# A change to a kernel

A Trainium2 kernel in raw Bass. Each change is traced through the code before it is run; then its result is given, and at the end why.

## The inputs

From the reference program:

~~~python
D_MODEL = 1024
BATCH = 1
SEQ = 512
DEPTH = 2
GRID_W = 64
MIX_WIDTH = 2 * D_MODEL
FOURIER_WIDTH = MIX_WIDTH // 2
N_FOURIER_GROUPS = 4
FOURIER_GROUP = FOURIER_WIDTH // N_FOURIER_GROUPS
ATTN_WIDTH = MIX_WIDTH - FOURIER_WIDTH
HEAD_DIM = 128
N_Q_HEADS = ATTN_WIDTH // HEAD_DIM
N_KV_HEADS = 2
Q_PER_KV = N_Q_HEADS // N_KV_HEADS
KV_WIDTH = N_KV_HEADS * HEAD_DIM
Q_BLOCK = 128
ROPE_THETA = 10000.0
ROPE_AXIS_DIM = HEAD_DIM // 2
RNN_WIDTH = MIX_WIDTH
N_RNN_BLOCKS = 16
RNN_BLOCK = RNN_WIDTH // N_RNN_BLOCKS
CONV_WIDTH = 4
CONV_LEFT = 2
RG_LRU_C = 8.0
NORM_EPS = 1e-6
EVEN_IN_WIDTH = 2 * FOURIER_WIDTH + ATTN_WIDTH + 2 * KV_WIDTH + ATTN_WIDTH
EVEN_SPLITS = (FOURIER_WIDTH,
               2 * FOURIER_WIDTH,
               2 * FOURIER_WIDTH + ATTN_WIDTH,
               2 * FOURIER_WIDTH + ATTN_WIDTH + KV_WIDTH,
               2 * FOURIER_WIDTH + ATTN_WIDTH + 2 * KV_WIDTH)
DEPTH_2 = 1
CHUNK = 64
EPS = 1e-6
GDN_HEADS = 8
GDN_DK = 128
def setup_inputs(seed=0):
    out = dict(first_inputs(seed))
    for name, value in second_inputs(seed + 1).items():
        if name != "x":
            out[name + "_2"] = value
    return out
def setup_inputs(seed=0):
    import zlib
    import numpy as np
    out = dict(_drawn_inputs(seed))
    spreads = {}
    factors = {'q_gain': 8.0,
     'k_gain': 4.675,
     'gate_a_b': 8.0,
     'gate_x_b': 5.785,
     'gdn_out_norm_w_2': 3.96,
     'hgrn_out_norm_w_2': 2.722,
     'norm_xattn_w_2': 5.196,
     'norm_mem_w_2': 5.15,
     'router_group_b_2': 64.0,
     'router_expert_b_2': 30.743,
     'final_norm_w_2': 7.628,
     'norm_ffn_w_2': 8.0}
    for name, (base, spread) in spreads.items():
        noise = np.random.default_rng([zlib.crc32(name.encode()), seed]).standard_normal(out[name].shape)
        drawn = base * np.exp(spread * noise) if base else spread * noise
        out[name] = jnp.asarray(drawn.astype(out[name].dtype))
    for name, factor in factors.items():
        out[name] = (out[name] * factor).astype(out[name].dtype)
    return out
~~~

## The kernel

This version passes the check below. Parts that the changes do not touch are left out, as marked.

~~~python
from contextlib import ExitStack
import numpy as np
import concourse.bass as bass
from concourse import mybir
F32 = mybir.dt.float32
F32R = mybir.dt.float32r
I32 = mybir.dt.int32
U32 = mybir.dt.uint32
ACT = mybir.ActivationFunctionType
ALU = mybir.AluOpType
AX = mybir.AxisListType
P = 128
SEQ = 512
NT = SEQ // P
D = 1024
KD = D // P
HD = 128
EPS = 1e-6
BIG = 1e30
GROUPS, GROUP = 4, 256
NQ, NKV = 8, 2
# ... lines 22 to 26 left out
MEM = 256
# ... lines 28 to 31 left out
BLK = 64
# ... lines 33 to 36 left out
SPL = 2
# ... lines 38 to 42 left out
    half = GROUP // 2
# ... lines 44 to 46 left out
    half = SEQ // 2
# ... lines 48 to 51 left out
    col = (s % grid_w).astype(np.float32)[:, None] * inv[None, :]
# ... lines 53 to 76 left out
def build(nc, io):
    ctx = ExitStack()
    sems = {}
    REUSED = {
# ... lines 81 to 123 left out
        "g_cum": ("gate_done", 4 * RB),
# ... lines 125 to 133 stand in the diff
        "rt_pe": ("ab_done", 2),
# ... lines 135 to 140 left out
    def after(name, n):
        return sem(name), (REUSED[name][1] + n if name in REUSED else n)
    def sem(name):
        if name in REUSED:
            name = REUSED[name][0]
        if name not in sems:
            sems[name] = ctx.enter_context(nc.semaphore(name))
        return sems[name]
# ... lines 149 to 166 left out
    ident, m_le, m_gt, m_addT, m_addS = (masks[:, k] for k in range(5))
# ... lines 168 to 178 left out
    psum = [ctx.enter_context(nc.psum_tensor(f"bank{b}", [P, 512], F32)) for b in range(8)]
# ... lines 180 to 186 left out
    units, panels = [], []
# ... lines 188 to 196 left out
    def panel(srcs, evac, nj=4):
# ... lines 198 to 225 left out
    even_in, even_out = io["even_w_in"][0], io["even_w_out"][0]
    odd_in, odd_out = io["odd_w_in"][0], io["odd_w_out"][0]
# ... lines 228 to 230 left out
    pn = {}
# ... lines 232 to 243 left out
    OUT0 = panels[pn["odd_out"][0]]["units"][0]
# ... lines 245 to 259 left out
    resid = view("resid", 0, [P, NT, D])
    hT_hi, hT_lo = view("hT_hi", 1, [P, KD, SEQ], F32R), view("hT_lo", 2, [P, KD, SEQ], F32R)
    xs = view("xs", 3, [P, NT, D])
    prow = view("prow", 7, [P, 3, P], at=12288)
    normed = {"even": xs, "odd": view("xs_odd", 4, [P, NT, D]), "final": view("xs_final", 7, [P, NT, D]), "x": xs, "ffn": xs, "last": xs}
# ... lines 265 to 271 left out
    HC, HS = GROUP // 2, SEQ // 2
# ... lines 273 to 293 left out
    final_gain = view("final_gain", 3, [P, D])
# ... lines 295 to 323 left out
    mem_tok, mem_xs = view("mem_tok", 5, [P, MEM // P, D]), view("mem_xs", 5, [P, MEM // P, D], at=8192)
# ... lines 325 to 333 left out
    hnT = view("hnT", 4, [P, KD, SEQ])
    ffn_gain = view("ffn_gain", 7, [P, D])
# ... lines 336 to 355 left out
    weight = scratch("weight", [P, 2, NT])
# ... lines 357 to 381 left out
    picked = [view(f"picked{t}", 1 + t // 2, [P, 2, D], at=8192 * (t % 2)) for t in range(NT)]
    last_gain = view("last_gain", 4, [P, D])
    G_EVEN, G_ODD, G_MIX, G_X, G_MEM, CONV_B, LB, LAM = 0, 8, 16, 24, 32, 40, 56, 72
    CONV_W, GATE_AB, GATE_XB, CONV2 = PAR1, PAR1 + 64, PAR1 + 96, PAR2
    SS, RS, DECAY, HALF, LBC, OML, ST, SUMS = 0, 4, 8, 40, 72, 80, 96, 136
# ... lines 387 to 389 left out
    def col(c, n=1):
        return small[:, c:c + n]
# ... lines 392 to 401 left out
        def wait(self):
            self.eng.wait_ge(self.sem, self.n)
        def link(self, ins):
            self(ins)
            self.wait()
# ... lines 407 to 417 left out
    def tall_bank(p, j):
# ... lines 419 to 430 stand in the diff
            return psum[base + f // 2][:, (f % 2) * MEM:(f % 2) * MEM + MEM]
        return psum[(base + f) % 8][:]
# ... lines 433 to 435 left out
    block = ctx.enter_context(nc.Block())
# ... lines 437 to 449 stand in the diff
            if u["src"].shape[1] == KD:
                dst = dst.rearrange("p k (h n) -> p (k h) n", h=2)
            sp.dma_start(dst, u["src"]).then_inc(sem(f"raw_in{s}"), 16)
# ... lines 453 to 458 left out
        def fetch(b, e, ks, first=False):
# ... lines 460 to 480 left out
        with sp.If(n_over > 0):
# ... lines 482 to 485 left out
            sp.wait_ge(sem("y_saved"), 16 * BLOCKS)
        together(sp, 24)
        sp.wait_ge(sem("y_saved"), 16 * NE)
        y_at = y_dram[0:2 * SEQ].rearrange("(a t p) d -> p t a d", p=P, t=NT)
        for t in range(NT):
# ... lines 491 to 497 stand in the diff
        eng.wait_ge(sem(f"raw_in{n % RAW}"), 16 * (n // RAW + 1))
    @block.gpsimd
    def _(pool):
        def load(dst, src, name):
            pool.dma_start(dst, src).then_inc(sem(name), 16)
        def rows(r, k, src):
# ... lines 504 to 511 left out
        rows(CONV_B, 0, vec(io["conv_b"][0]))
        rows(LB, 0, io["hgrn_lb_2"].rearrange("l (r p) -> (l r) p", p=P))
        rows(LAM, 0, io["rglru_lambda"][0].rearrange("l (r p) -> (l r) p", p=P))
        rows(0, 1, io["conv_w"][0].rearrange("l (r p) -> (l r) p", p=P))
# ... lines 516 to 522 stand in the diff
        load(dft_c[:], io["c_dft_c"].rearrange("(k p) n -> p k n", p=P), "dft_in")
# ... lines 524 to 531 left out
        load(out_norm[:, 0], io["gdn_out_norm_w_2"].to_broadcast([P, HD]), "late_in")
# ... lines 533 to 539 stand in the diff
                load(gate_w[blk % 2][:, g], io[w][0][:, blk].rearrange("d c e -> c d e"), f"gates_in{blk % 2}")
# ... lines 541 to 548 left out
        pool.wait_ge(sem("rg_prod"), RB)
# ... lines 550 to 556 stand in the diff
        pool.wait_ge(*after("h_saved", 16))
# ... lines 558 to 579 left out
        last = panels[pn["br_b"][-1]]
        pool.wait_ge(sem("panel_done"), last["done"] + last["nj"])
        load(mem_tok[:], io["mem_2"][0].rearrange("(t p) d -> p t d", p=P), "mem_in")
        together(pool, 21)
        load(ffn_gain[:], io["norm_ffn_w_2"].to_broadcast([P, D]), "router_in")
        load(w_router[:, :, 0:NG], io["router_group_w_2"][0].rearrange("(k p) n -> p k n", p=P), "router_in")
# ... lines 586 to 592 stand in the diff
        load(hn_dram[2 * SEQ:], xs[0:1, 0], "hn_saved")
        pool.memset(xg[:], 0.0).then_inc(sem("xg_clear"), 1)
        def gather(b):
            if b:
                pool.wait_ge(sem("x_T"), b)
            pool.indirect_dma_start(out=xg[:], out_offset=None, in_=hn_dram,
                                    in_offset=bass.IndirectOffsetOnAxis(ap=tok_of[:, b:b + 1], axis=0),
                                    bounds_check=2 * SEQ, oob_is_err=False).then_inc(sem("x_rows"), 16)
# ... lines 601 to 622 left out
    def _(pe):
        stage_n = [0]
        def stage(wait=True):
# ... lines 626 to 628 left out
        def gemm(ps, act_in, feature, ntok=SEQ):
            for p in ps:
                pan = panels[p]
                if p >= 2:
                    old = panels[p - 2]
                    pe.wait_ge(sem("evac_act" if old["evac"] == "A" else "evac_dve"), old["at"] + old["nj"])
                for ui, m in enumerate(pan["units"]):
                    pe.wait_ge(sem("lo_done"), m + 1)
                    last_unit = ui == len(pan["units"]) - 1
                    wh, wl = w_hi[m % SPL], w_lo[m % SPL]
                    for j in range(pan["nj"]):
                        for k in range(4):
                            kk = 4 * ui + k
                            ah, al = act_in(kk)
                            first, last = kk == 0, last_unit and k == 3
                            if feature:
                                js = slice(j * P, j * P + P)
                                pairs = [(wh[:, k, js], ah), (wl[:, k, js], ah), (wh[:, k, js], al)]
                                out = psum[4 * (p % 2) + j][:, 0:ntok]
                            else:
                                js = slice(j * P, j * P + P)
                                pairs = [(ah[:, js], wh[:, k]), (ah[:, js], wl[:, k]), (al[:, js], wh[:, k])]
                                out = psum[4 * (p % 2) + j][:]
                            for x, (st, mv) in enumerate(pairs):
                                mm = pe.matmul(out, st, mv, start=first and x == 0, stop=last and x == 2)
                        if last_unit:
# ... lines 655 to 668 stand in the diff
            there = set()
            def f(k):
                if k not in there:
                    there.add(k)
                    pe.wait_ge(sem("norm_lo"), feat_at[name] + k + 1)
# ... lines 674 to 677 left out
        pe.transpose(psum[0][:, 0:KD], prow[0:KD, 0], ident[0:KD, 0:KD]).then_inc(sem("par_T"), 1)
# ... lines 679 to 681 left out
        stage(wait=False)
        pe.wait_ge(sem("dft_in"), 16 * 5)
        for i in range(GROUPS * NT // 2):
            g = i // (NT // 2)
            if i % 4 == 0:
                done = panels[pn["f_in"][i // 4]]
# ... lines 688 to 717 left out
        stage(wait=False)
# ... lines 719 to 721 left out
        stage(wait=False)
# ... lines 723 to 754 left out
        for i in range(n_i):
# ... lines 756 to 760 left out
            for k in range(NT):
                tr = pe.transpose(psum[4 + i % 2][:, k * P:k * P + P], probs[i % 4][:, k * P:k * P + P], ident)
            tr.then_inc(sem("at_tr"), 1)
# ... lines 764 to 767 left out
        def mix(k):
            if k < KD:
                return mixf_hi[:, k], mixf_lo[:, k]
# ... lines 771 to 777 stand in the diff
            pe.wait_ge(sem("evac_act" if old["evac"] == "A" else "evac_dve"), old["at"] + old["nj"])
            m = panels[p]["units"][0]
            pe.wait_ge(sem("lo_done"), m + 1)
            wh, wl = w_hi[m % SPL], w_lo[m % SPL]
# ... lines 782 to 788 left out
                mm.then_inc(sem("panel_done"), 1)
        def gates(blk):
            src = panels[pn["xr"][blk // 2]]
            pe.wait_ge(sem("evac_dve"), src["at"] + blk % 2 + 1)
# ... lines 793 to 805 left out
        stage(wait=False)
        def rnn_unit(o, u):
            if u == 0:
                if o == 0:
                    last = panels[pn["r_gate"][-1]]
# ... lines 811 to 826 left out
                    mm.then_inc(sem("panel_done"), 1)
# ... lines 828 to 838 left out
# ... lines 839 to 845 stand in the diff
        pe.wait_ge(sem("evac_dve"), last["at"] + last["nj"])
        for k in range(KD):
            ah, al = hT(k)
            for x, (st, mv) in enumerate(((wab_hi[:, k], ah), (wab_lo[:, k], ah), (wab_hi[:, k], al))):
                mm = pe.matmul(psum[ab_base][0:2 * HEADS], st, mv, start=k == 0 and x == 0, stop=k == KD - 1 and x == 2)
        mm.then_inc(sem("ab_done"), 1)
        for f in range(2 * HEADS):
# ... lines 853 to 855 left out
            if f == 3:
                pe.wait_ge(sem("ab_act"), 1)
                for t in range(NT):
                    tr = pe.transpose(psum[ab_base + 1][:, t * 16:t * 16 + 16], ab_rows[:, t * P:t * P + P], ident[0:16, 0:16])
# ... lines 860 to 866 left out
        for f in range(2 * HEADS):
            if f >= 4:
                pe.wait_ge(*after("l2_mul", f - 3))
            for t in range(NT):
                c = L2 + f * NT + t
                tr = pe.transpose(psum[l2_base + f % 4][:, t * P:t * P + P], col(c).to_broadcast([P, P]), ident)
# ... lines 873 to 878 left out
        def two(e, b, at, f, inc=None):
# ... lines 880 to 883 left out
        def two_T(e, b, at, f, inc=None):
# ... lines 885 to 1000 left out
        stage(wait=False)
# ... lines 1002 to 1004 left out
        last = panels[pn["i"][-1]]
# ... lines 1006 to 1045 left out
        stage(wait=False)
# ... lines 1047 to 1051 left out
        stage(wait=False)
# ... lines 1053 to 1059 stand in the diff
                    tr.then_inc(sem("norm_T"), 1)
        pe.wait_ge(sem("norm_lo"), feat_at["mem"] + KD)
# ... lines 1062 to 1065 left out
        last = panels[pn["xv"][-1]]
        pe.wait_ge(sem("evac_act"), last["at"] + last["nj"])
        norm("x")
        gemm(pn["xq"], hT_as_it_comes("x"), True)
        stage(wait=False)
        last = panels[pn["xq"][-1]]
# ... lines 1072 to 1092 left out
        for i in range(n_x):
# ... lines 1094 to 1098 left out
            for m in range(MEM // P):
                tr = pe.transpose(psum[4 + i % 2][:, m * P:m * P + P], xprobs[i % 4][:, m * P:m * P + P], ident)
            tr.then_inc(sem("xa_tr"), 1)
            if i % NT == 1 and i >= NT:
                xattend(i // NT - 1)
        xattend(XH - 1)
# ... lines 1105 to 1116 stand in the diff
        for t in range(NT):
            for k in range(KD):
                mm = pe.matmul(psum[0][:, t * R:t * R + R], hnT[:, k, t * P:t * P + P], w_router[:, k], start=k == 0, stop=k == KD - 1)
# ... lines 1120 to 1136 left out
        def rows_T(b, first=False):
            pe.wait_ge(sem("x_rows"), 16 * b + 16)
            if not first:
                pe.wait_ge(sem("x_lo"), b)
            for f in range(KD):
                rows = xg[:, 512 * (f // 4) + f % 4:512 * (f // 4) + 512:4]
                out = psum[2][:, f * BLK:f * BLK + BLK]
                if f:
                    tr = pe.transpose(out, rows, ident[0:BLK, 0:BLK])
# ... lines 1146 to 1148 left out
        def gate_up(b, first=False):
# ... lines 1150 to 1161 left out
        def acts_T(b, first=False):
# ... lines 1163 to 1170 left out
        def down(b, first=False):
# ... lines 1172 to 1208 left out
    def _(act):
        stage_n = [0]
        next_hi = [0]
        def stage(wait=True):
# ... lines 1213 to 1216 left out
        def hi_to(m_end):
            while next_hi[0] < min(m_end, len(split_of)):
                m = next_hi[0]
                n = split_of[m]
                raw_arrived(act, n)
                if m >= SPL:
                    act.wait_ge(sem(unit_free[m - SPL][0]), unit_free[m - SPL][1])
                act.activation(w_hi[m % SPL][:], raw[n % RAW][:], ACT.Copy).then_inc(sem("hi_done"), 1)
                next_hi[0] += 1
        def gemm(ps, evac, ahead=SPL):
            for x, p in enumerate(ps):
                m0 = panels[p]["units"][0]
                hi_to(m0 + 2)
                if x and evac:
                    read(ps[x - 1], x - 1, evac)
                hi_to(m0 + len(panels[p]["units"]))
            if ahead:
                hi_to(next_hi[0] + 1)
            if evac:
                read(ps[-1], len(ps) - 1, evac)
            hi_to(panels[ps[-1]]["units"][-1] + 1 + ahead)
        def read(p, x, evac):
            for j in range(panels[p]["nj"]):
                act.wait_ge(sem("panel_done"), panels[p]["done"] + j + 1)
                ins = evac(x, j, psum[4 * (p % 2) + j])
                if panels[p]["evac"] == "A":
# ... lines 1243 to 1277 stand in the diff
        for i in range(0, GROUPS * NT // 2, 2):
            act.wait_ge(sem("z_done"), i + 1)
            for dst, src in z_parts(i):
                act.activation(dst, src, ACT.Copy).then_inc(sem("z_act"), 1)
        for k, (r, n, c) in enumerate(((KD, 104 - KD, KD), (0, 128, PAR1), (0, 96, PAR2))):
            act.wait_ge(sem("par_T"), k + 2)
            act.activation(pcol(c, n), psum[5 + k][:, r:r + n], ACT.Copy).then_inc(sem("par_done"), 1)
        act.wait_ge(sem("lam_abs"), 1)
        act.activation(col(T1, 32), col(T0, 32), ACT.Exp, scale=-1.0).then_inc(sem("lam_exp"), 1)
# ... lines 1287 to 1306 left out
        stage(wait=False)
# ... lines 1308 to 1315 left out
        def evac(i):
            h, t = i // NT, i % NT
            act.wait_ge(sem("at_tr"), i + 1)
            if h >= 2:
                act.wait_ge(sem("at_av"), h - 1)
            act.activation(pT[h % 2][:, :, t * P:t * P + P], psum[4 + i % 2][:].rearrange("p (k s) -> p k s", s=P),
                           ACT.Copy).then_inc(sem("at_pT"), 1)
# ... lines 1323 to 1325 left out
        for i in range(n_i):
# ... lines 1327 to 1329 left out
            act.activation(probs[i % 4][:], psum[i % 4][:], ACT.Exp, bias=col(T0 + i % 32), scale=HD ** -0.5,
                           accum_out=col(SUMS + i)).then_inc(sem("at_exp"), 1)
# ... lines 1332 to 1336 left out
        evac(n_i - 1)
        head_hi(NQ - 2)
        head_hi(NQ - 1)
# ... lines 1340 to 1346 stand in the diff
                f = 2 * i + j
                if f >= XC:
                    act.wait_ge(sem("ix"), 2 * (f - XC) + 2)
                act.wait_ge(sem("panel_done"), tall_end(pn["xr"][i], j))
                act.activation(xc[:, f % XC], tall_bank(pn["xr"][i], j)[:], ACT.Identity, scale=pcol(CONV_W + 2 * RB + f),
                               bias=pcol(CONV_B + f)).then_inc(sem("conv_base"), 1)
        def gate_silu(i):
            for j in range(2):
                act.wait_ge(sem("panel_done"), tall_end(pn["r_gate"][i], j))
# ... lines 1356 to 1382 left out
            act.wait_ge(sem("panel_done"), tall_end(pn["r_gate"][-1]))
            act.wait_ge(sem("rg_prod"), 4 * k + 4)
            act.activation(rp_hi[:, 4 * k:4 * k + 4], rgate[:, 4 * k:4 * k + 4], ACT.Copy).then_inc(sem("rp_hi"), 1)
        first = panels[TALL]["units"][0]
# ... lines 1387 to 1414 left out
        stage(wait=False)
# ... lines 1416 to 1434 left out
        hi_to(OUT0 + 4)
        roots(7)
        hi_to(OUT0 + 7)
# ... lines 1438 to 1445 stand in the diff
            qs = qkvT[:, 4 * x:4 * x + 4]
            act.activation(qs, qs, ACT.Silu).then_inc(sem("silu2"), 1)
            if x == 2:
                act.wait_ge(sem("w_ab_in"), 16)
                act.activation(wab_hi[:], w_ab[:], ACT.Copy).then_inc(sem("ab_hi"), 1)
        def conv2_base(x, j, bank):
# ... lines 1452 to 1454 left out
            return act.activation(qkvT[:, f], bank[:], ACT.Copy, scale=pcol(CONV2 + 72 + f)).then_inc(sem("conv2_base"), 1)
# ... lines 1456 to 1467 left out
        act.activation(col(T1, 32), col(T1, 32), ACT.Exp, scale=-1.0).then_inc(sem("g_act"), 1)
# ... lines 1469 to 1474 left out
        def gbank(e, b, at=0, n=256):
# ... lines 1476 to 1528 left out
                    act.wait_ge(sem("evac_dve"), last["at"] + 4 * k + 4)
# ... lines 1530 to 1555 left out
        for h in H8:
            act.wait_ge(sem("h_kdT"), h + 1)
            act.activation(hkd[:, h], psum[h][:].rearrange("p (t d) -> p t d", d=P), ACT.Copy).then_inc(sem("h_kdev"), 1)
        stage()
        for t in range(NT):
            for hg in range(2):
                act.wait_ge(*after("hs_ope", 2 * t + hg + 1))
                act.activation(hintra[:, t, 4 * hg:4 * hg + 4], psum[4 + 2 * (t % 2) + hg][:].rearrange("p (h d) -> p h d", d=P),
                               ACT.Copy).then_inc(sem("hs_o"), 1)
        stage()
# ... lines 1566 to 1572 stand in the diff
        hi_to(next_hi[0] + 1)
        last = panels[pn["mix_out"][-1]]
        act.wait_ge(sem("evac_dve"), last["at"] + last["nj"])
# ... lines 1576 to 1593 left out
        for i in range(n_x):
# ... lines 1595 to 1597 left out
            act.activation(xprobs[i % 4][:], psum[i % 4][:, 0:MEM], ACT.Exp, bias=col(T0 + i), scale=XD ** -0.5,
                           accum_out=col(SUMS + i)).then_inc(sem("xa_exp"), 1)
# ... lines 1600 to 1608 left out
        def gu_hi(b, us, first=False):
            for u in us:
                act.wait_ge(*after(f"e_in{u}", 16 * b + 16))
                if not first:
# ... lines 1613 to 1623 stand in the diff
        act.activation(weight[:, 1], weight[:, 1], ACT.Exp).then_inc(sem("rt_act"), 1)
        stage()
        def d_hi(b, u, first=False):
# ... lines 1627 to 1629 left out
            act.activation(e_hi[4 + u][:], eraw[4 + u][:], ACT.Copy).then_inc(sem("d_hi"), 1)
        def gu_out(b, g, first=False):
# ... lines 1632 to 1636 left out
        def silu_of_gate(b, first=False):
# ... lines 1638 to 1641 left out
        def x_hi(b, first=False):
# ... lines 1643 to 1646 left out
        def h_hi(b, first=False):
# ... lines 1648 to 1651 left out
        def y_half(b, u, first=False):
# ... lines 1653 to 1684 left out
        with act.If(n_over > 0):
            with act.Fori(NE, BLOCKS) as b:
# ... lines 1687 to 1693 left out
                h_hi(b)
# ... lines 1695 to 1701 stand in the diff
        stage_n = [0]
        next_lo = [0]
        def stage(wait=True):
# ... lines 1705 to 1708 left out
        def lo_to(m_end):
            while next_lo[0] < min(m_end, len(split_of)):
                m = next_lo[0]
                dve.wait_ge(sem("hi_done"), m + 1)
# ... lines 1713 to 1719 stand in the diff
                if x and evac:
                    read(ps[x - 1], x - 1, evac)
                lo_to(m0 + len(panels[p]["units"]))
            if ahead:
# ... lines 1724 to 1763 stand in the diff
# ... lines 1764 to 1774 left out
# ... lines 1775 to 1783 stand in the diff
        stage()
        for i in range(1, GROUPS * NT // 2, 2):
            dve.wait_ge(sem("z_done"), i + 1)
            for dst, src in z_parts(i):
                dve.tensor_copy(dst, src).then_inc(sem("z_dve"), 1)
# ... lines 1789 to 1799 left out
        for i in range(KD):
            dve.wait_ge(sem("y_odd"), i + 1)
            even, odd = psum[i][:, 1:HS], y_odd[:, i]
# ... lines 1803 to 1817 left out
        last = panels[pn["qkv"][-1]]
# ... lines 1819 to 1825 left out
        for t in range(NT):
            if t in (1, 2):
                lo_to(next_lo[0] + 1)
            for buf, h0, n, gi in parts:
# ... lines 1830 to 1839 left out
                last = dve.tensor_tensor(x, rot1[:, 0:n], rot2[:, 0:n], ALU.add)
# ... lines 1841 to 1870 left out
# ... lines 1871 to 1879 stand in the diff
# ... lines 1880 to 1882 left out
                dve.wait_ge(sem("panel_done"), tall_end(pn["xr"][i], j))
# ... lines 1884 to 1887 left out
                tap(3, slice(0, SEQ - 1), slice(1, SEQ)).then_inc(sem("evac_dve"), 1)
# ... lines 1889 to 1892 left out
        def recurrence(blk):
# ... lines 1894 to 1904 left out
            src = panels[pn["r_gate"][blk // 2]]
# ... lines 1906 to 1911 left out
        first = panels[TALL]["units"][0]
# ... lines 1913 to 1931 left out
        stage(wait=False)
# ... lines 1933 to 1948 left out
        lo_to(OUT0 + 6)
        recurrence(15)
        lo_to(OUT0 + 7)
# ... lines 1952 to 1964 stand in the diff
# ... lines 1965 to 1967 left out
            for back in (1, 2, 3):
                ins = dve.scalar_tensor_tensor(qkvT[:, f, back:SEQ], bank[:, 0:SEQ - back], pcol(CONV2 + (3 - back) * 24 + f),
# ... lines 1970 to 2004 left out
        def gbank(e, b, at=0):
# ... lines 2006 to 2112 left out
                def evac(x, j, bank):
                    f = 4 * x + j
                    own.link(dve.tensor_tensor(gate_b[:, f], bank[:], gate_b[:, f], ALU.mult))
                    return dve.tensor_tensor(merged[:, f], merged[:, f], gate_b[:, f], ALU.add)
# ... lines 2117 to 2143 left out
        last = panels[pn["f"][-1]]
# ... lines 2145 to 2153 left out
        last = panels[pn["q"][-1]]
# ... lines 2155 to 2179 left out
        stage()
# ... lines 2181 to 2187 stand in the diff
        norm_T("mem", G_MEM, memT_hi, memT_lo, MEM // P)
        lo_to(next_lo[0] + 1)
        norm_rows("x", resid)
# ... lines 2191 to 2207 left out
        for i in range(n_x):
# ... lines 2209 to 2211 left out
            own.link(dve.reciprocal(col(SUMS + i), col(SUMS + i)))
            dve.tensor_scalar(xprobs[i % 4][:], xprobs[i % 4][:], col(SUMS + i), None, ALU.mult).then_inc(sem("xa_norm"), 1)
            if i % NT == 3 and i >= NT:
# ... lines 2215 to 2228 stand in the diff
            own(dve.tensor_scalar(slot_id[:, a * NT:a * NT + NT], tokid[:], float(a * SEQ - NOBODY), None, ALU.add))
        own(dve.tensor_scalar(row_end[:], ident[:, BLK - 1:BLK], float(2 * SEQ - NOBODY), float(NOBODY), ALU.mult, ALU.add))
# ... lines 2231 to 2271 left out
        pos, eid, first, further, r = per_t[0:5]
# ... lines 2273 to 2315 left out
        def product(b, first=False):
# ... lines 2317 to 2350 left out
        with dve.If(n_over > 0):
            with dve.Fori(NE, BLOCKS) as b:
                gu_lo(b, range(4))
                x_lo(b)
                product(b)
# ... lines 2356 to 2368 stand in the diff
          "mem_2", "norm_mix_w_2", "w_in_2", "conv_w_2", "gdn_a_log_2", "gdn_dt_bias_2", "gdn_out_norm_w_2",
# ... lines 2370 to 2373 left out
def kernel(**inputs):
# ... lines 2375 to 2379 left out
    io = {name: nc.dram_tensor(name, a.shape, mybir.dt.from_np(a.dtype), kind="ExternalInput").ap()
          for name, a in arrays.items()}
    io["out"] = nc.dram_tensor("out", (1, SEQ, D), F32, kind="ExternalOutput").ap()
# ... lines 2383 to 2385 left out
~~~

## The check

Each version is built for the chip and then run in the instruction-level simulator with its race detector on. The run must end, and the outputs must be finite and agree with the reference within bounds. A version can fail by a data race, a semaphore race, a deadlock, NaN or inf, wrong values, a read of memory that it has not written, or a refusal by the build. The simulator fills memory that was never written with NaN and refuses most reads of bytes that still belong to an earlier tile.

## Change 1, to the kernel above

~~~diff
--- before.py
+++ after.py
@@ -125,9 +125,12 @@
         "router_in": ("h_saved", 16),
         "last_in": ("h_back", 16),
         "late_in": ("dft_in", 80),
-        "out_saved": ("picked3", 16),
+        "out_saved": ("x_in2", 32),
         "final_in": ("rope_in", 16),
-        "picked0": ("x_in", 16),
+        "picked0": ("x_in0", 16),
+        "picked2": ("x_in1", 16),
+        "picked3": ("x_in2", 16),
+        "e_in4": ("x_in3", 16),
         "mem_in": ("gain_in", 32),
         "picked1": ("first_in", 32),
         "hnT_act": ("rg_tanh", 2 * RB),
@@ -419,12 +422,18 @@
         return psum[4 + 2 * ((p - TALL) % 2) + j]
     def tall_end(p, j=1):
         return panels[p]["done"] + j + 1
-    rows_at, norm_at, feat_at = {}, {}, {}
-    r = n = f = 0
+    rows_at, feat_at = {}, {}
+    r = f = 0
     for name, tiles, features in (("even", NT, KD), ("odd", NT, KD), ("final", NT, 0), ("mix", NT, KD), ("mem", MEM // P, KD),
                                   ("x", NT, KD), ("ffn", NT, 0), ("last", NT, 0)):
-        rows_at[name], norm_at[name], feat_at[name] = r, n, f
-        r, n, f = r + tiles, n + 1, f + features
+        rows_at[name], feat_at[name] = r, f
+        r, f = r + tiles, f + features
+    def at_row(name, t):
+        if name == "final":
+            return rows_at["final"] + max(2 * t, 1)
+        if name == "mix":
+            return rows_at["final"] + min(2 * t + 3, 2 * NT)
+        return rows_at[name] + t + 1
     def norm_bank(name, f):
         base = 4 * (pn[{"even": "f_in", "odd": "xr", "mix": "qkv2", "mem": "xk", "x": "xq"}[name]][0] % 2)
         if name == "mem":
@@ -437,13 +446,16 @@
     @block.sync
     def _(sp):
         x_rows = io["x"][0].rearrange("(t p) d -> p t d", p=P)
-        sp.dma_start(resid[:], x_rows).then_inc(sem("x_in"), 16)
+        def x_tiles(ts):
+            for t in ts:
+                sp.dma_start(resid[:, t], x_rows[:, t]).then_inc(sem(f"x_in{t}"), 16)
         sp.dma_start(ident, io["c_masks"][0]).then_inc(sem("first_in"), 16)
         sp.dma_start(prow[G_EVEN:G_EVEN + KD, 0], io["even_norm"][0].rearrange("(r p) -> r p", p=P)).then_inc(sem("first_in"), 16)
+        x_tiles((0, 1))
         for u in units:
             n, s = u["n"], u["n"] % RAW
             if n == 1:
-                sp.wait_ge(sem("x_in"), 16)
+                x_tiles((2, 3))
             if n >= RAW:
                 sp.wait_ge(sem("lo_done"), units[n - RAW]["split"] + 1)
             dst = raw[s][:]
@@ -491,7 +503,7 @@
             sp.dma_start(picked[t][:], y_at[:, t]).then_inc(sem(f"picked{t}"), 16)
         out = io["out"][0].rearrange("(t p) d -> p t d", p=P)
         for t in range(NT):
-            sp.wait_ge(sem("norm_rows"), rows_at["last"] + t + 1)
+            sp.wait_ge(sem("norm_rows"), at_row("last", t))
             sp.dma_start(out[:, t], resid[:, t]).then_inc(sem("out_saved"), 16)
         sp.wait_ge(*after("out_saved", 16 * NT))
     def raw_arrived(eng, n):
@@ -516,7 +528,7 @@
         rows(64, 1, io["gate_a_b"][0].rearrange("l r p -> (l r) p"))
         rows(96, 1, io["gate_x_b"][0].rearrange("l r p -> (l r) p"))
         rows(0, 2, io["conv_w_2"][0].rearrange("l (r p) -> (l r) p", p=P))
-        pool.wait_ge(sem("x_in"), 16)
+        pool.wait_ge(sem("x_in3"), 16)
         pool.wait_ge(sem("raw_in1"), 16)
         load(masks[:, 1:], io["c_masks"][1:].rearrange("k p n -> p k n"), "dft_in")
         load(tokid[:], io["c_tok"], "dft_in")
@@ -533,7 +545,7 @@
         load(out_norm[:, 1], io["hgrn_out_norm_w_2"].to_broadcast([P, HD]), "late_in")
         load(gdn_par[:, 0], io["gdn_a_log_2"].to_broadcast([P, HEADS]), "late_in")
         load(gdn_par[:, 1], io["gdn_dt_bias_2"].to_broadcast([P, HEADS]), "late_in")
-        pool.wait_ge(sem("norm_rows"), rows_at["odd"] + NT)
+        pool.wait_ge(sem("norm_rows"), at_row("odd", NT - 1))
         load(r_dram.rearrange("(t p) d -> p t d", p=P), resid[:], "resid_out")
         def gate_weights(blk):
             for g, w in enumerate(("gate_a_w", "gate_x_w")):
@@ -550,7 +562,7 @@
         pool.wait_ge(sem("resid_out"), 16)
         load(resid[:], r_dram.rearrange("(t p) d -> p t d", p=P), "resid_back")
         load(final_gain[:], io["final_norm"].rearrange("(a d) -> a d", a=1).to_broadcast([P, D]), "final_in")
-        pool.wait_ge(sem("norm_rows"), rows_at["final"] + NT)
+        pool.wait_ge(sem("norm_rows"), at_row("final", NT - 1))
         load(h_dram.rearrange("(t p) d -> p t d", p=P), resid[:], "h_saved")
         pool.wait_ge(sem("norm_lo"), feat_at["mix"] + KD)
         load(hT_dram, hT_lo[:], "hT_saved")
@@ -586,7 +598,7 @@
         load(w_router[:, :, NG:], io["router_expert_w_2"][0].rearrange("(k p) n -> p k n", p=P), "router_in")
         load(b_router[:, 0:NG], io["router_group_b_2"].to_broadcast([P, NG]), "router_in")
         load(b_router[:, NG:], io["router_expert_b_2"].to_broadcast([P, NE]), "router_in")
-        pool.wait_ge(sem("norm_rows"), rows_at["ffn"] + NT)
+        pool.wait_ge(sem("norm_rows"), at_row("ffn", NT - 1))
         hn_at = hn_dram[0:2 * SEQ].rearrange("(a t p) d -> p a t d", p=P, t=NT)
         for a in range(2):
             load(hn_at[:, a], xs[:], "hn_saved")
@@ -655,14 +667,22 @@
                             mm.then_inc(sem("panel_done"), 1)
                     if not last_unit:
                         mm.then_inc(sem("unit_used"), 1)
-        def norm(name):
-            rows = normed[name]
-            for t in range(NT):
-                pe.wait_ge(sem("norm_rows"), rows_at[name] + t + 1)
-                for f in range(KD):
-                    tr = pe.transpose(norm_bank(name, f)[:, t * P:t * P + P], rows[:, t, f * P:f * P + P], ident)
-                    if t == NT - 1:
-                        tr.then_inc(sem("norm_T"), 1)
+        def turn(name, t, fs):
+            pe.wait_ge(sem("norm_rows"), at_row(name, t))
+            for f in fs:
+                tr = pe.transpose(norm_bank(name, f)[:, t * P:t * P + P], normed[name][:, t, f * P:f * P + P], ident)
+                if t == NT - 1:
+                    tr.then_inc(sem("norm_T"), 1)
+        def norm(name, after_panels=None):
+            if after_panels is None:
+                for t in range(NT):
+                    turn(name, t, range(KD))
+                return
+            for half, p in enumerate(after_panels):
+                pe.wait_ge(sem("evac_dve"), panels[p]["at"] + panels[p]["nj"])
+                for t in range(NT - 1):
+                    turn(name, t, range(4 * half, 4 * half + 4))
+            turn(name, NT - 1, range(KD))
         def hT(k):
             return hT_hi[:, k], hT_lo[:, k]
         def hT_as_it_comes(name):
@@ -771,7 +791,7 @@
             return mixa_hi[:, k - KD], mixa_lo[:, k - KD]
         gemm(pn["even_out"], mix, False)
         stage(wait=False)
-        norm("odd")
+        norm("odd", pn["even_out"])
         stage(wait=False)
         def tall(p, act_in):
             old = panels[p - 2]
@@ -839,7 +859,7 @@
         rnn_unit(0, 3)
         rnn_unit(1, 3)
         stage(wait=False)
-        norm("mix")
+        norm("mix", pn["odd_out"])
         gemm(pn["qkv2"], hT_as_it_comes("mix"), True)
         pe.wait_ge(sem("ab_lo"), 1)
         last = panels[pn["qkv2"][-2]]
@@ -1053,7 +1073,7 @@
         last = panels[pn["mix_out"][0]]
         pe.wait_ge(sem("evac_dve"), last["at"] + last["nj"])
         for t in range(MEM // P):
-            pe.wait_ge(sem("norm_rows"), rows_at["mem"] + t + 1)
+            pe.wait_ge(sem("norm_rows"), at_row("mem", t))
             for f in range(KD):
                 tr = pe.transpose(norm_bank("mem", f)[:, t * P:t * P + P], mem_xs[:, t, f * P:f * P + P], ident)
                 if t == MEM // P - 1:
@@ -1105,12 +1125,18 @@
         stage()
         gemm(pn["xo"], lambda k: (xo_hi[:, k], xo_lo[:, k]), False)
         stage(wait=False)
-        for t in range(NT):
-            pe.wait_ge(sem("norm_rows"), rows_at["ffn"] + t + 1)
-            for f in range(KD):
-                tr = pe.transpose(psum[f][:, t * P:t * P + P], xs[:, t, f * P:f * P + P], ident)
+        first = 4 * (pn["xo"][0] % 2)
+        def turn_ffn(t, fs):
+            pe.wait_ge(sem("norm_rows"), at_row("ffn", t))
+            for f in fs:
+                tr = pe.transpose(psum[(first + f) % 8][:, t * P:t * P + P], xs[:, t, f * P:f * P + P], ident)
                 if t == NT - 1:
                     tr.then_inc(sem("hnT_pe"), 1)
+        for half, p in enumerate(pn["xo"]):
+            pe.wait_ge(sem("evac_dve"), panels[p]["at"] + panels[p]["nj"])
+            for t in range(NT - 1):
+                turn_ffn(t, range(4 * half, 4 * half + 4))
+        turn_ffn(NT - 1, range(KD))
         pe.wait_ge(*after("hnT_act", KD))
         pe.wait_ge(*after("router_in", 16 * 5))
         R = NG + NE
@@ -1243,35 +1269,32 @@
                     ins.then_inc(sem("evac_act"), 1)
         def to(dst, func=ACT.Copy, **kw):
             return lambda x, j, bank: act.activation(dst(x, j), bank[:], func, **kw)
-        def norm_rows(name, src, nt=NT, before=None):
-            for t in range(nt):
-                if before == "final":
-                    act.wait_ge(sem("norm_rows"), rows_at["final"] + t + 1)
-                elif before == "summed":
-                    act.wait_ge(*after("summed", t + 1))
-                elif before:
-                    act.wait_ge(sem("evac_dve"), panels[before]["at"] + t + 1)
-                act.activation((mem_xs if name == "mem" else normed[name])[:, t], src[:, t], ACT.Square,
-                               accum_out=col(SS + t)).then_inc(sem("norm_ss"), 1)
-            act.wait_ge(sem("norm_var"), norm_at[name] + 1)
-            act.activation(col(RS, nt), col(SS, nt), ACT.Sqrt).then_inc(sem("norm_std"), 1)
+        def square(name, src, t):
+            act.activation((mem_xs if name == "mem" else normed[name])[:, t], src[:, t], ACT.Square,
+                           accum_out=col(SS + t)).then_inc(sem("norm_ss"), 1)
+        def root(name, t):
+            act.wait_ge(sem("norm_var"), at_row(name, t))
+            act.activation(col(RS + t), col(SS + t), ACT.Sqrt).then_inc(sem("norm_std"), 1)
+        def norm_rows(name, src, tiles=range(NT), added=None):
+            for t in tiles:
+                if added:
+                    act.wait_ge(sem("evac_dve"), panels[added]["at"] + t + 1)
+                square(name, src, t)
+                root(name, t)
         def norm_T(name, g, hi, nt=NT):
             for f in range(KD):
                 act.wait_ge(sem("norm_T"), feat_at[name] + (f | 1 if name == "mem" else f) + 1)
                 bank = norm_bank(name, f)
                 act.activation(hi[:, f], bank, ACT.Copy, scale=pcol(g + f)).then_inc(sem("norm_hi"), 1)
-        def norm(name, src, g, hi, before=None, ahead=0):
-            norm_rows(name, src, before=before)
-            hi_to(next_hi[0] + ahead)
-            if hi is not None:
-                norm_T(name, g, hi)
         act.wait_ge(sem("dve_stage"), 1)
         stage()
-        act.wait_ge(sem("x_in"), 16)
-        norm_rows("even", resid)
         act.wait_ge(sem("par_T"), 1)
         act.activation(pcol(G_EVEN, KD), psum[0][:, 0:KD], ACT.Copy).then_inc(sem("par_done"), 1)
-        hi_to(2)
+        for t in range(NT):
+            act.wait_ge(sem(f"x_in{t}"), 16)
+            norm_rows("even", resid, (t,))
+            if t == 1:
+                hi_to(1)
         norm_T("even", G_EVEN, hT_hi)
         gemm(pn["f_in"], to(lambda x, j: finT[:, 4 * x + j]))
         stage()
@@ -1340,7 +1363,8 @@
         stage()
         gemm(pn["even_out"], None, ahead=1)
         stage(wait=False)
-        norm("odd", resid, G_ODD, hT_hi, before=pn["even_out"][-1], ahead=1)
+        norm_rows("odd", resid, added=pn["even_out"][-1])
+        norm_T("odd", G_ODD, hT_hi)
         stage(wait=False)
         def conv_base(i):
             for j in range(2):
@@ -1438,8 +1462,14 @@
         rnn_hi(3)
         hi_to(OUT0 + 9)
         stage(wait=False)
-        norm("final", resid, None, None, before=pn["odd_out"][-1], ahead=1)
-        norm("mix", resid, G_MIX, hT_hi, before="final")
+        for t in range(NT + 1):
+            if t < NT:
+                norm_rows("final", resid, (t,), added=pn["odd_out"][-1])
+            if t:
+                act.wait_ge(sem("norm_rows"), at_row("final", t - 1))
+                norm_rows("mix", resid, (t - 1,))
+        hi_to(next_hi[0] + 1)
+        norm_T("mix", G_MIX, hT_hi)
         def silu2(x):
             last = panels[pn["qkv2"][x]]
             act.wait_ge(sem("evac_dve"), last["at"] + last["nj"])
@@ -1566,7 +1596,7 @@
         branch("b", pn["br_b"])
         stage()
         act.wait_ge(*after("mem_in", 16))
-        norm_rows("mem", mem_tok, MEM // P)
+        norm_rows("mem", mem_tok, range(MEM // P))
         gemm(pn["mix_out"], None, ahead=1)
         stage(wait=False)
         norm_T("mem", G_MEM, memT_hi, MEM // P)
@@ -1613,11 +1643,11 @@
                     act.wait_ge(sem("gu_used"), 4 * b + (u - 3))
                 act.activation(e_hi[u][:], eraw[u][:], ACT.Copy).then_inc(sem("gu_hi"), 1)
         stage(wait=False)
-        norm("ffn", resid, None, None, before=pn["xo"][-1])
+        norm_rows("ffn", resid, added=pn["xo"][-1])
         gu_hi(0, range(3), True)
         for f in range(KD):
             act.wait_ge(*after("hnT_pe", f + 1))
-            act.activation(hnT[:, f], psum[f][:], ACT.Copy).then_inc(sem("hnT_act"), 1)
+            act.activation(hnT[:, f], psum[(4 * (pn["xo"][0] % 2) + f) % 8][:], ACT.Copy).then_inc(sem("hnT_act"), 1)
         act.wait_ge(*after("rt_exp", 1))
         act.activation(logits[:, :, 0:NG], logits[:, :, 0:NG], ACT.Exp).then_inc(sem("rt_act"), 1)
         act.wait_ge(*after("rt_exp", 2))
@@ -1695,7 +1725,9 @@
                 for u in range(2):
                     y_half(b, u)
         stage()
-        norm("last", resid, None, None, before="summed")
+        for t in range(NT):
+            act.wait_ge(*after("summed", t + 1))
+            norm_rows("last", resid, (t,))
     @block.vector
     def _(dve):
         own = Chain(dve, "dve_own")
@@ -1713,7 +1745,7 @@
                 dve.tensor_tensor(w_lo[m % SPL][:], raw[split_of[m] % RAW][:], f32(w_hi[m % SPL][:]),
                                   ALU.subtract).then_inc(sem("lo_done"), 1)
                 next_lo[0] += 1
-        def gemm(ps, evac, ahead=SPL, before_last=None):
+        def gemm(ps, evac, ahead=SPL, before_last=None, read_last=True):
             for x, p in enumerate(ps):
                 m0 = panels[p]["units"][0]
                 lo_to(m0 + 2)
@@ -1724,40 +1756,45 @@
                 lo_to(next_lo[0] + 1)
             if before_last:
                 before_last()
-            if evac:
+            if evac and read_last:
                 read(ps[-1], len(ps) - 1, evac)
             lo_to(panels[ps[-1]]["units"][-1] + 1 + ahead)
         def read(p, x, evac):
             for j in range(panels[p]["nj"]):
-                dve.wait_ge(sem("panel_done"), panels[p]["done"] + j + 1)
-                evac(x, j, psum[4 * (p % 2) + j]).then_inc(sem("evac_dve"), 1)
+                read_one(p, x, j, evac)
+        def read_one(p, x, j, evac):
+            dve.wait_ge(sem("panel_done"), panels[p]["done"] + j + 1)
+            evac(x, j, psum[4 * (p % 2) + j]).then_inc(sem("evac_dve"), 1)
         def add_to(dst):
             def evac(x, j, bank):
                 d = dst[:, j, x * 512:x * 512 + 512]
                 return dve.tensor_tensor(d, bank[:], d, ALU.add)
             return evac
-        def norm_rows(name, src, nt=NT, rows=None, gain=None):
+        def variance(name, t):
+            dve.wait_ge(sem("norm_ss"), at_row(name, t))
+            dve.tensor_scalar(col(SS + t), col(SS + t), 1.0 / D, EPS, ALU.mult, ALU.add).then_inc(sem("norm_var"), 1)
+        def scale(name, src, t, rows=None, gain=None):
             out = rows if rows is not None else (mem_xs if name == "mem" else normed[name])
-            dve.wait_ge(sem("norm_ss"), rows_at[name] + nt)
-            dve.tensor_scalar(col(SS, nt), col(SS, nt), 1.0 / D, EPS, ALU.mult, ALU.add).then_inc(sem("norm_var"), 1)
-            dve.wait_ge(sem("norm_std"), norm_at[name] + 1)
-            own.link(dve.reciprocal(col(RS, nt), col(RS, nt)))
-            for t in range(nt):
-                if gain is None:
-                    ins = dve.tensor_scalar(out[:, t], src[:, t], col(RS + t), None, ALU.mult)
-                else:
-                    ins = dve.scalar_tensor_tensor(out[:, t], src[:, t], col(RS + t), gain[:], ALU.mult, ALU.mult)
-                ins.then_inc(sem("norm_rows"), 1)
+            dve.wait_ge(sem("norm_std"), at_row(name, t))
+            own.link(dve.reciprocal(col(RS + t), col(RS + t)))
+            if gain is None:
+                ins = dve.tensor_scalar(out[:, t], src[:, t], col(RS + t), None, ALU.mult)
+            else:
+                ins = dve.scalar_tensor_tensor(out[:, t], src[:, t], col(RS + t), gain[:], ALU.mult, ALU.mult)
+            ins.then_inc(sem("norm_rows"), 1)
+        def norm_rows(name, src, tiles=range(NT), add=None, **kw):
+            for x, t in enumerate(tiles):
+                if add:
+                    add(t)
+                if x:
+                    scale(name, src, tiles[x - 1], **kw)
+                variance(name, t)
+            scale(name, src, tiles[-1], **kw)
         def norm_T(name, g, hi, lo, nt=NT):
             for f in range(KD):
                 dve.wait_ge(sem("norm_hi"), feat_at[name] + (f | 1 if name == "mem" else f) + 1)
                 bank = norm_bank(name, f)
                 dve.scalar_tensor_tensor(lo[:, f], bank, pcol(g + f), f32(hi[:, f]), ALU.mult, ALU.subtract).then_inc(sem("norm_lo"), 1)
-        def norm(name, src, g, hi, lo, ahead=0, **kw):
-            norm_rows(name, src, **kw)
-            lo_to(next_lo[0] + ahead)
-            if hi is not None:
-                norm_T(name, g, hi, lo)
         def softplus(z, e, out, tmp, n):
             own.link(dve.tensor_scalar(tmp, e, 2.0, None, ALU.add))
             own.link(dve.reciprocal(tmp, tmp))
@@ -1775,9 +1812,9 @@
         own(dve.memset(zz[:, :, :, :, 1, 0:1], 0.0))
         own.wait()
         stage()
-        dve.wait_ge(sem("x_in"), 16)
-        norm_rows("even", resid)
-        lo_to(2)
+        norm_rows("even", resid, (0, 1))
+        lo_to(1)
+        norm_rows("even", resid, (2, 3))
         dve.wait_ge(sem("par_done"), 1)
         norm_T("even", G_EVEN, hT_hi, hT_lo)
         gemm(pn["f_in"], None)
@@ -1871,9 +1908,12 @@
         head_lo(NQ - 2)
         head_lo(NQ - 1)
         stage()
-        gemm(pn["even_out"], add_to(resid), ahead=1)
+        gemm(pn["even_out"], add_to(resid), ahead=1, read_last=False)
         stage(wait=False)
-        norm("odd", resid, G_ODD, hT_hi, hT_lo, ahead=1)
+        def added(ps):
+            return lambda t: read_one(ps[-1], len(ps) - 1, t, add_to(resid))
+        norm_rows("odd", resid, add=added(pn["even_out"]))
+        norm_T("odd", G_ODD, hT_hi, hT_lo)
         stage(wait=False)
         def conv(i):
             for j in range(2):
@@ -1952,13 +1992,24 @@
         rnn_lo(3)
         lo_to(OUT0 + 8)
         dve.wait_ge(sem("resid_back"), 16)
-        for x, p in enumerate(pn["odd_out"]):
-            read(p, x, add_to(resid))
-            lo_to(OUT0 + 9)
+        read(pn["odd_out"][0], 0, add_to(resid))
+        lo_to(OUT0 + 9)
         stage(wait=False)
         dve.wait_ge(*after("final_in", 16))
-        norm("final", resid, None, None, None, rows=resid, gain=final_gain)
-        norm("mix", resid, G_MIX, hT_hi, hT_lo, ahead=1)
+        add = added(pn["odd_out"])
+        for t in range(NT + 2):
+            if t < NT:
+                add(t)
+            if 1 <= t <= NT:
+                scale("final", resid, t - 1, rows=resid, gain=final_gain)
+            if t < NT:
+                variance("final", t)
+            if t >= 2:
+                scale("mix", resid, t - 2)
+            if 1 <= t <= NT:
+                variance("mix", t - 1)
+        norm_T("mix", G_MIX, hT_hi, hT_lo)
+        lo_to(next_lo[0] + 1)
         def conv2(x, j, bank):
             f = 4 * x + j
             if f == 16:
@@ -2181,7 +2232,7 @@
         branch("b", pn["br_b"])
         stage()
         dve.wait_ge(*after("mem_in", 16))
-        norm_rows("mem", mem_tok, MEM // P)
+        norm_rows("mem", mem_tok, range(MEM // P))
         dve.wait_ge(sem("h_back"), 16)
         gemm(pn["mix_out"], add_to(resid), ahead=1)
         stage(wait=False)
@@ -2215,14 +2266,14 @@
                 xhead_lo(i // NT - 1)
         xhead_lo(XH - 1)
         stage()
-        gemm(pn["xo"], add_to(resid))
+        gemm(pn["xo"], add_to(resid), read_last=False)
         def gu_lo(b, us):
             for u in us:
                 dve.wait_ge(sem("gu_hi"), 4 * b + u + 1)
                 dve.tensor_tensor(e_lo[u][:], eraw[u][:], f32(e_hi[u][:]), ALU.subtract).then_inc(sem("gu_lo"), 1)
         stage(wait=False)
         dve.wait_ge(*after("router_in", 16 * 5))
-        norm("ffn", resid, None, None, None, gain=ffn_gain)
+        norm_rows("ffn", resid, add=added(pn["xo"]), gain=ffn_gain)
         gu_lo(0, range(3))
         own(dve.tensor_scalar(iota_neg[:], iota[:, 0:EPG], float(-P), None, ALU.add))
         for a in range(2):
@@ -2356,13 +2407,12 @@
                 d_lo(b, range(2))
                 h_lo(b)
         stage()
-        for t in range(NT):
+        dve.wait_ge(*after("last_in", 16))
+        def sum_up(t):
             dve.wait_ge(*after(f"picked{t}", 16))
-            own(dve.scalar_tensor_tensor(resid[:, t], picked[t][:, 0], weight[:, 0, t:t + 1], resid[:, t], ALU.mult, ALU.add))
-            own.wait()
+            own.link(dve.scalar_tensor_tensor(resid[:, t], picked[t][:, 0], weight[:, 0, t:t + 1], resid[:, t], ALU.mult, ALU.add))
             dve.scalar_tensor_tensor(resid[:, t], picked[t][:, 1], weight[:, 1, t:t + 1], resid[:, t], ALU.mult, ALU.add).then_inc(sem("summed"), 1)
-        dve.wait_ge(*after("last_in", 16))
-        norm("last", resid, None, None, None, rows=resid, gain=last_gain)
+        norm_rows("last", resid, add=sum_up, rows=resid, gain=last_gain)
     ctx.close()
 INPUTS = ["x", "even_norm", "even_w_in", "fourier_w", "q_gain", "k_gain", "even_w_out", "odd_norm", "odd_w_in",
           "conv_w", "conv_b", "gate_a_w", "gate_a_b", "gate_x_w", "gate_x_b", "rglru_lambda", "odd_w_out", "final_norm",
~~~

### Trace

1. Hunks in order, no judgement.
 - REUSED: `x_in` becomes `x_in0..3`; `picked0`, `picked2`, `picked3`, `e_in4`, `out_saved` share them.
 - `at_row` replaces `norm_at`; "final" and "mix" get interleaved counts.
 - sync: `resid` is loaded by four DMAs, tiles 0 and 1 before unit 0, tiles 2 and 3 before unit 1.
 - gpsimd: `x_in3` wait; `at_row` waits.
 - PE: `turn`, and `norm(name, after_panels)` for "odd" and "mix"; ffn transposes use rotated banks.
 - ACT: `square`/`root` per tile; even par copy moved first; `hi_to` calls moved; final/mix interleaved; ffn banks; last per tile.
 - DVE: `read_last=False`, `read_one`, `variance`, `scale`; the last panel is added inside the norm; `sum_up`.

2. Semaphore sharing. `sem` resolves one level. `x_in2` gets 16 from the load, 16 from `picked3`, then 64 from `out_saved`. `after("picked3", 16)` is 32 and `after("out_saved", 64)` is 96, so base 32 is right. `picked0` and `picked2` wait for 32 on `x_in0` and `x_in1`. Their DMAs follow the whole network, so ACT's early wait for 16 cannot meet them. `e_in4` starts at 16 on `x_in3`. The printed gate waits use `*after(f"e_in{u}", ...)`; the matching wait in `d_hi` is left out, so its form is not shown.

3. Even norm. Does DVE read `resid` before it lands, having lost its `x_in` wait? ACT waits `x_in{t}`, squares and increments `norm_ss`; DVE's `variance` waits `at_row("even", t)` = t+1, and `scale` waits `norm_std` t+1. The order is transitive.
 Trips: ACT square 0, root 0 (needs norm_var 1); DVE var 0, scale 0, var 1; ACT square 1, root 1; DVE scale 1, then `lo_to(1)` needs hi_done 1. ACT issues `hi_to(1)` after t=1, and unit 0's raw load follows tiles 0 and 1 on sync without a wait. Tiles 2 and 3 are issued at n==1, which waits on nothing earlier. No cycle.
 ACT now waits `par_T` 1 before the rows. PE makes that transpose from `prow` and `ident`; the lines just before it are left out. The lines between that transpose and PE's later row transposes into bank 0 are also left out. Moving the copy earlier only helps.

4. Odd norm on DVE. `gemm(pn["even_out"], ..., read_last=False)` reads panel 0 and leaves panel 1. Its last `lo_to` reaches one unit beyond the panel: with SPL = 2 that needs an earlier unit freed by PE, not an evacuation of panel 1. The sequence is add 0, var 0, add 1, scale 0, var 1, add 2, scale 1, var 2, add 3, scale 2, var 3, scale 3. ACT waits `panels[added]["at"] + t + 1`, squares, then waits norm_var. Each step needs only an earlier one.
 The extra prefetch of one unit is dropped on both engines. The following absolute positions start from `panels[TALL]["units"][0]`; the calls themselves are left out.

5. Odd norm on PE: does a transpose hit a bank that DVE still reads? Half 0 waits for panel `even_out[0]` and writes features 0..3 at `norm_bank`'s base; half 1 waits for all of `even_out[1]` and writes features 4..7. With `xr[0]` two after `even_out[0]` (`tall` takes `panels[p - 2]` as its old panel), base equals 4*(even_out[0] % 2), so half 0 stays in the evacuated four banks. Panel 1's banks are touched only after its four adds. The Trainium skill forbids two engines on one bank and quadrant at once; the evac_dve waits keep them apart.
 `norm_T` increments come only at t=3, f = 0..7, after tiles 0..2 of both halves. The skill states that matmuls complete in program order, so count f+1 covers all four tiles.

6. Final/mix counts. rows_at["final"] = 8. `at_row` gives f0=9, f1=10, m0=11, f2=12, m1=13, f3=14, m2=15, m3=16.
 ACT issues f0; f1, m0; f2, m1; f3, m2; m3. This matches for norm_ss and norm_std.
 DVE variances: f0 | f1, m0 | f2, m1 | f3, m2 | m3. Scales: t=1 f0; t=2 f1, m0; t=3 f2, m1; t=4 f3, m2; t=5 m3. Both match the numbers.

7. Deadlock between them? At t=1 DVE adds tile 1, scales f0 (std 9), computes var f1 (ss 10), then var m0 (ss 11). ACT squares f1, roots it at var 10, waits norm_rows 9 (already given by scale f0), squares m0. At t=2: add 2, scale f1 (std 10), var f2 (ss 12), scale m0 (std 11), var m1 (ss 13); ACT roots m0 at var 11, squares f2 after add 2, waits norm_rows 10, squares m1. At t=4: scale f3, scale m2, var m3; ACT waits norm_rows 14 and squares m3. It closes.

8. Shared columns. Mix t reuses SS+t and RS+t of final t. Square m(t) overwrites SS+t after ACT's own root f(t) and after norm_rows of f(t), which DVE gives after reading RS+t. Root m(t) writes RS+t later still. `scale("mix")` reads the in-place result of `scale("final")` through norm_rows → ACT → norm_std, so the same-engine read has a semaphore chain, which the Trainium skill's VectorE page demands. `h_saved` waits 14, which comes after f3 and all earlier scales.

9. Does mix overwrite something live? Formerly all four final adds preceded the first mix square; now only adds 0 and 1 do, so PE may still run tiles 2 and 3 of `odd_out[1]`. The entry of `normed` for "mix" is not in the printed dictionary and its line is left out. It cannot share `final_gain`'s bytes at row 0, because the old code would already have raced there, with its first square released by norm_rows of final tile 0. An overlay of the odd_out operands cannot be excluded from print. `xs_final` itself was already written after add 0 in the passing version.

10. PE mix norm: waits 11, 13, 15, then 16. Half banks follow `qkv2[0]`, two after `odd_out[0]`, by the reasoning of step 5. ACT's `hi_to(next_hi[0] + 1)` needs only units PE has finished; DVE's matching `lo_to` now follows `norm_T`, and PE needs that unit only afterwards.

11. ffn: `first = 4 * (pn["xo"][0] % 2)`; ACT reads `(4 * (pn["xo"][0] % 2) + f) % 8`, the same bank. The router product into psum[0] still waits `hnT_act` KD. DVE now waits `router_in` before adding the last xo panel. Pool's loads follow `together(pool, 21)`, and DVE's `stage(wait=False)` precedes its wait, so its stage count does not hang on that add. The stage mark now comes before the final reads, but those touch only psum and `resid`; PE has explicit evac waits and the `resid` DMAs wait on norm_rows.

12. mem and x: mem rows are 17 and 18, x from 19. Both sides pass tile ranges; `range(2)[-1]` is 1. Last: DVE sum 0, var 0, sum 1, scale 0; ACT waits summed t+1. `own.link` sits between the two sums, and each output DMA waits for its own row. `last_in` is awaited earlier, and its load has no printed dependence on the sums.

13. Weighing: every printed count and cycle closes. The riskiest new access is PE's early transposes beside DVE's last-panel adds, closed by `pe.wait_ge(sem("evac_dve"), panels[p]["at"] + panels[p]["nj"])`. Remaining doubt lies in the unseen place of "mix" rows (a race) and the unseen `e_in4` wait. The forecast is a pass.

Verdict before the run: it passes the check (chance of passing: 79 in 100).

### Result

The version failed with a semaphore race.

~~~text
SemaphoreRace: DVE (I-16317) waits for semaphore $104 x_in2 >= 32, which can be met by SP (I-647) (incremented it to 32) and also by SP (I-649) (incremented it to 48): on hardware the wait may pass after either.
~~~

## Trying a fix

DVE's wait for `x_in2 >= 32` is `after("picked3", 16)` in `sum_up(3)`. Of the two SP increments named, the one to 32 is the `picked3` load; the one to 48 is the first output DMA, since `out_saved` shares `x_in2`. That DMA waits only for `at_row("last", 0)`. The new `norm_rows("last", resid, add=sum_up, ...)` scales tile 0 right after `sum_up(1)`, before DVE waits for `picked3`. So the increment follows neither the wait nor the `picked3` increment. Previously all four sums preceded every scale. With the order and SP's waits kept, `out_saved` needs a semaphore whose last wait precedes that scale. `x_in0` fits: load 16, `picked0` 32, and `sum_up(0)` waits before scale 0. `x_in1` would also fit only through `sum_up(2)`'s wait, which is too late.

~~~diff
--- before.py
+++ after.py
@@ -126,5 +126,5 @@
         "last_in": ("h_back", 16),
         "late_in": ("dft_in", 80),
-        "out_saved": ("x_in2", 32),
+        "out_saved": ("x_in0", 32),
         "final_in": ("rope_in", 16),
         "picked0": ("x_in0", 16),
~~~

Each output DMA follows a `norm_rows` increment that DVE gives after its wait for `x_in0 >= 32`, so no `out_saved` increment can meet that wait. The base stays 32 and SP's final wait stays 96. `x_in2` then ends at 32. No semaphore is added, and the interleaved last norm is kept. The remaining risk is a second fault hidden by this one, perhaps in left-out waits or bytes reused by the "mix" rows; a pass is likely. Chance of passing: 87 in 100.

The patched version passed the check.

The run confirms that basing `out_saved` on `x_in0` removes the race and that the rest of the change passes; the patched version was not run on a chip. It cures the fault by existing order and gives up no overlap.

## Why change 1 failed

For a wait for at least a count, an increment that the wait does not count and that could stand in for a counted one must be ordered after the wait, or after the increments that it counts. Before the change the removed loop gave the first order: every `picked` wait came before any last `norm_rows`.

A chip is exposed too (not run). The Trainium skill's DMA page says that two DMAs in flight sharing a semaphore can fill the count before the first has fully landed; DVE could then sum stale `picked3` bytes.

The trace in hindsight. Step 2 failed. It settled the sharing by "so base 32 is right" and by "ACT's early wait for 16 cannot meet them". That checked sums and the oldest waiter, but not whether the output increments come after DVE's wait for `picked3`.

Step 12 wrote down the order that breaks this, "sum 0, var 0, sum 1, scale 0", and noted "each output DMA waits for its own row", yet did not set it against `dve.wait_ge(*after(f"picked{t}", 16))` at t = 3. Step 13's "every printed count and cycle closes" does not test that order, and its remaining doubts lay elsewhere.

The printed code was enough: the `-` lines of the last DVE hunk show the loop that protected the old sharing `("picked3", 16)`, and the `+` lines show `sum_up` moved inside `norm_rows`.

To carry over. When a change pipelines a loop whose semaphores are shared under cumulative bases, check for each wait that every increment of the next user is ordered after that wait or after the increments it counts, not only that the base adds up.
